# A change to a kernel

A Trainium2 kernel in raw Bass. Each change is traced through the code before it is run; then its result is given, and at the end why.

## The inputs

From the reference program:

~~~python
D_MODEL = 1024
BATCH = 1
SEQ = 256
DEPTH = 2
D_FF = 2816
NORM_EPS = 1e-6
LRU_WIDTH = 512
LRU_HEADS = 8
LRU_HEAD_DIM = LRU_WIDTH // LRU_HEADS
LRU_CONV_WIDTH = 4
LRU_C = 8.0
MLA_HEADS = 8
QK_NOPE_DIM = 64
QK_ROPE_DIM = 32
V_HEAD_DIM = 64
Q_LORA_RANK = 384
KV_LORA_RANK = 256
ROPE_THETA = 10000.0
Q_BLOCK = 128
CONV_CH = 512
CONV_WIDTH = 31
N_BRANCH = 3
IN_A = 2 * LRU_WIDTH
IN_B = Q_LORA_RANK + KV_LORA_RANK + QK_ROPE_DIM
IN_C = 2 * CONV_CH
IN_G = N_BRANCH * D_MODEL
D_IN = IN_A + IN_B + IN_C + IN_G
MAX_POS_OFFSET = 4096
HEAD_DIM = 64
FOX_HEADS = 4
NSA_HEADS = 8
NSA_KV_GROUPS = 2
DIL_HEADS = 4
MIX_WIDTH = (FOX_HEADS + NSA_HEADS + DIL_HEADS) * HEAD_DIM
DIL_PATTERNS = ((128, 1), (512, 4), (2048, 16))
ROPE_THETA_2 = 500000.0
ROPE_DIM = HEAD_DIM // 4
CMP_BLOCK = 32
CMP_STRIDE = 16
CMP_HIDDEN = 4 * HEAD_DIM
SEL_BLOCK = 64
SEL_TOPK = 16
NSA_WINDOW = 512
CONV_WIDTH_2 = 3
RMS_EPS = 1e-6
NEG_INF = -1e30
FORCE_SCORE = 1e9
N_IN = sum(IN_SPLITS)
def setup_inputs(seed=0):
    out = dict(first_inputs(seed))
    for name, value in second_inputs(seed + 1).items():
        if name != "x":
            out[name + "_2"] = value
    return out
def setup_inputs(seed=0):
    import zlib
    import numpy as np
    out = dict(_drawn_inputs(seed))
    spreads = {}
    factors = {'ffn1_norm': 3.328,
     'lru_b_gate': 32.303,
     'q_norm': 8.0,
     'kv_norm': 5.043,
     'conv_ln_g': 2.842,
     'ffn2_norm': 3.959,
     'b_nsa_gate_2': 8.0,
     'cmp_pos_k_2': 4.987,
     'conv_b_2': 4.937,
     'conv_ln_b': 5.925,
     'conv_b_out': 3.657}
    for name, (base, spread) in spreads.items():
        noise = np.random.default_rng([zlib.crc32(name.encode()), seed]).standard_normal(out[name].shape)
        drawn = base * np.exp(spread * noise) if base else spread * noise
        out[name] = __import__('jax').numpy.asarray(drawn.astype(out[name].dtype))
    for name, factor in factors.items():
        out[name] = (out[name] * factor).astype(out[name].dtype)
    return out
~~~

## The kernel

This version passes the check below. Parts that the changes do not touch are left out, as marked.

~~~python
import concourse.bass as bass
from concourse import mybir
from contextlib import ExitStack
import numpy as np
F32 = mybir.dt.float32
F32R = mybir.dt.float32r
I32 = mybir.dt.int32
ACT = mybir.ActivationFunctionType
ALU = mybir.AluOpType
AX = mybir.AxisListType
T = 256
P = 128
D = 1024
KT = D // P
DEPTH = 2
FF = 2816
FT = FF // P
# ... lines 18 to 20 left out
SPLIT_SLOTS = 4
AHEAD = 3
FFN_AHEAD = 4
# ... lines 24 to 27 left out
RAW_UNITS2 = 3
LOG_EXP = "natural_log_exp_and_others"
# ... lines 30 to 48 left out
    at, out = 0, {}
# ... lines 50 to 92 left out
        self.freed_until, main, last, self.before = {"a": 0, "v": 0}, 0, {}, {}
# ... lines 94 to 126 left out
        self.marks, self.last = marks, last
class Signal:
    def __init__(self, sem, per, ahead=0):
        self.sem, self.per, self.ahead = sem, per, ahead
# ... lines 131 to 138 left out
    last = {("lr", 0): ("li", 1), ("uq", 0): ("uq", 1), ("uq", 2): ("uq", 3), ("uk", 0): ("uv", 1)}
# ... lines 140 to 153 left out
VB_COLS = 288
# ... lines 155 to 193 left out
FFN2_AT = len(UNIT_ORDER2)
# ... lines 195 to 208 left out
ALL_UNITS = UNITS1 * DEPTH + UNITS2 * DEPTH
LAYER1_AT = [l * len(UNITS1) for l in range(DEPTH)]
LAYER2_AT = [DEPTH * len(UNITS1) + l * len(UNITS2) for l in range(DEPTH)]
def build(nc, io):
    with ExitStack() as ctx:
        def sbuf(name, shape, dt=F32, stack=ctx):
            return stack.enter_context(nc.sbuf_tensor(name, shape, dt))
        raw = sbuf("raw", [P, RAW_SLOTS, 16 * P])
        w_hi = sbuf("w_hi", [P, SPLIT_SLOTS, 16 * P], F32R)
        w_lo = sbuf("w_lo", [P, SPLIT_SLOTS, 16 * P], F32R)
        x = sbuf("x", [P, KT, T])
        h_hi = sbuf("h_hi", [P, KT, T], F32R)
        h_lo = sbuf("h_lo", [P, KT, T], F32R)
# ... lines 222 to 226 left out
        std = sbuf("std", [P, T])
        rinv = sbuf("rinv", [P, T + 2])
        trig1 = sbuf("trig1", [P, T])
        cos2 = sbuf("cos2", [P, T])
        sin2 = sbuf("sin2", [P, T])
# ... lines 232 to 309 left out
        banks = [ctx.enter_context(nc.psum_tensor(f"bank{b}", [P, 512], F32)) for b in range(8)]
# ... lines 311 to 320 left out
        class Work:
            def __init__(self, tag, steps, *rules):
                self.g = Groups(steps, *rules)
                self.done_sem = signal(f"group_done_{tag}", self.g.marks, ahead=1)
# ... lines 325 to 328 left out
            def done(self, layer, group, more=0):
                return self.done_sem(layer, self.g.mark[group] + more)
# ... lines 331 to 337 left out
            def wait_banks_free(self, pe, layer, groups, taken=()):
# ... lines 339 to 351 left out
            def taken(self, layer, group, more=0):
                who, n = self.g.freer[group]
                return self.freed[who](layer, n + more)
        work1 = Work("1", layer_steps1())
# ... lines 356 to 358 left out
        turned = signal("turned")
        pos_in = signal("pos_in")
        turned2 = signal("turned2")
        trig_ready = signal("trig_ready")
# ... lines 363 to 373 left out
        n1 = Norms("1", 3, 3)
# ... lines 375 to 419 left out
        work2 = Work("2", layer_steps2(), FREER2, FIXED_BANK2)
        stream = Stream(ALL_UNITS, [(work1, l, mark) for l in range(DEPTH) for mark in used_marks1(work1.g.mark)]
                        + [(work2, l, mark) for l in range(DEPTH) for mark in used_marks2(work2.g.mark)])
        n2 = Norms("2", 4, 2)
        consts2_in = signal("consts2_in")
        trig2_ready = signal("trig2_ready")
# ... lines 426 to 457 left out
        def load_unit(sp, s, src, more=0):
            n = stream.units[s] * P
            if s >= RAW_SLOTS:
                sp.wait_ge(stream.lo_ready.sem, more + (s - RAW_SLOTS + 1))
            sp.dma_start(raw[:, s % RAW_SLOTS, 0:n], src).then_inc(stream.raw_full[s % RAW_SLOTS].sem, 16)
        def split_hi(act, s, more=0, half=0):
            n, before = stream.units[s] * P, s - SPLIT_SLOTS
            act.wait_ge(stream.raw_full[s % RAW_SLOTS].sem, half * 16 + 16 * (s // RAW_SLOTS + 1))
            if before >= 0:
                work, l, mark = stream.used[before]
                act.wait_ge(*work.done_sem(l, more + mark))
            act.activation(w_hi[:, s % SPLIT_SLOTS, 0:n], raw[:, s % RAW_SLOTS, 0:n], ACT.Copy).then_inc(stream.hi_ready.sem, 1)
        def split_lo(dve, s, more=0):
            n = stream.units[s] * P
            dve.wait_ge(stream.hi_ready.sem, more + (s + 1))
            dve.tensor_tensor(w_lo[:, s % SPLIT_SLOTS, 0:n], raw[:, s % RAW_SLOTS, 0:n],
                              w_hi[:, s % SPLIT_SLOTS, 0:n].bitcast(F32), ALU.subtract).then_inc(stream.lo_ready.sem, 1)
        def weights_ready(pe, s, more=0):
            pe.wait_ge(stream.lo_ready.sem, more + (s + 1))
        class Splitter:
            def __init__(self, one, units):
                self.one, self.next, self.units = one, 0, units
            def until(self, s):
                while self.next <= min(s, self.units - 1):
                    self.one(self.next)
                    self.next += 1
        def product(pe, out, s, block, x_hi, x_lo, start, stop, skip=False):
            hi = w_hi[:, s % SPLIT_SLOTS, block * P:block * P + P]
            lo = w_lo[:, s % SPLIT_SLOTS, block * P:block * P + P]
            pe.matmul(out, hi, x_hi, start=start, stop=False, skip_group_check=skip)
            pe.matmul(out, hi, x_lo, start=False, stop=False, skip_group_check=skip)
            return pe.matmul(out, lo, x_hi, start=False, stop=stop, skip_group_check=skip)
        def first_products(pe, nm, work, l, m, groups, stat):
            outs = [(work.out(g)[:, half * T:half * T + T], s, half) for g, s in groups for half in range(2)]
            for k in range(KT):
                pe.wait_ge(*nm.h_hi_ready(l, KT * m + k + 1))
                for out, s, half in outs:
                    at = slice((half * KT + k) * P, (half * KT + k + 1) * P)
                    pe.matmul(out, w_hi[:, s % SPLIT_SLOTS, at], h_hi[:, k], start=k == 0 and half == 0, stop=False,
                              skip_group_check=half == 1)
                    pe.matmul(out, w_lo[:, s % SPLIT_SLOTS, at], h_hi[:, k], start=False, stop=False, skip_group_check=half == 1)
            stat()
            for n, (out, s, half) in enumerate(outs):
                for k in range(KT):
                    if n == 0:
                        pe.wait_ge(*nm.h_ready(l, KT * m + k + 1))
                    at = slice((half * KT + k) * P, (half * KT + k + 1) * P)
                    last = pe.matmul(out, w_hi[:, s % SPLIT_SLOTS, at], h_lo[:, k], start=False, stop=k == KT - 1,
                                     skip_group_check=half == 1)
                if half:
                    last.then_inc(work.done_sem.sem, 1)
        def by_tiles(pe, work, l, groups, tile_ready, tile_used=None, stat_after=None, stat=None):
            outs = [(work.out(g)[:, half * T:half * T + T], s, half) for g, s in groups for half in range(2)]
            for k in range(KT):
                pe.wait_ge(*tile_ready(k))
                for n, (out, s, half) in enumerate(outs):
                    at = slice((half * KT + k) * P, (half * KT + k + 1) * P)
                    skip = half == 1
                    pe.matmul(out, w_hi[:, s % SPLIT_SLOTS, at], h_hi[:, k], start=k == 0 and half == 0, stop=False, skip_group_check=skip)
                    pe.matmul(out, w_hi[:, s % SPLIT_SLOTS, at], h_lo[:, k], start=False, stop=False, skip_group_check=skip)
                    last = pe.matmul(out, w_lo[:, s % SPLIT_SLOTS, at], h_hi[:, k], start=False, stop=k == KT - 1, skip_group_check=skip)
                    if k == KT - 1 and half:
                        last.then_inc(work.done_sem.sem, 1)
                if tile_used is not None and k < KT - 1:
# ... lines 522 to 524 left out
        def tokens_product(pe, out, s, at, width, x_hi, x_lo, start, stop):
            hi = w_hi[:, s % SPLIT_SLOTS, at:at + width]
            lo = w_lo[:, s % SPLIT_SLOTS, at:at + width]
# ... lines 528 to 530 left out
        def norm_pe(pe, work, nm, l, n, tokens=False):
            pe.wait_ge(*nm.sq_summed(l, KT * n + KT))
            pe.wait_ge(*work.bank_free(l, ("stat", n)))
            bank = work.out(("stat", n))
            last_sq = sq[:, (KT - 1) % 2]
            pe.matmul(bank[:, 0:T], ones, acc[:], start=True, stop=False)
            pe.wait_ge(*nm.sq_ready(l, KT * n + KT))
            last = pe.matmul(bank[:, 0:T], ones, last_sq, start=False, stop=True)
            if tokens:
                for q in range(2):
# ... lines 541 to 548 stand in the diff
            act.activation(into[:, 0:width], into[:, 0:width], ACT.Exp, scale=-0.5).then_inc(nm.std_ready.sem, 1)
        def gain1(l, n, t):
            return const[:, bass.ds(t + (CONST["gain1"] + KT * (3 * l + n)), 1)]
        def gain2(l, m, t):
            return const[:, bass.ds(t + (CONST["gain2"] + KT * (2 * l + m)), 1)]
        def raw_high(act, nm, t, gain):
            act.activation(h_hi[:, t], x[:, t], ACT.Identity, scale=gain).then_inc(nm.h_hi_ready.sem, 1)
        def raw_low(dve, nm, l, m, t, gain):
            dve.wait_ge(*nm.h_hi_ready(l, t + (KT * m + 1)))
            dve.scalar_tensor_tensor(h_lo[:, t], x[:, t], gain, h_hi[:, t].bitcast(F32), ALU.mult,
                                     ALU.subtract).then_inc(nm.h_ready.sem, 1)
        def scale_x(pool, nm, l, std_at):
# ... lines 561 to 568 stand in the diff
        def true_low(dve, nm, l, gain):
            for t in range(KT):
                dve.wait_ge(*nm.true_hi_ready(l, t + 1))
                dve.scalar_tensor_tensor(h_lo[:, t], scr[:, t], gain(t), h_hi[:, t].bitcast(F32), ALU.mult,
                                         ALU.subtract).then_inc(nm.true_ready.sem, 1)
        def square(act, nm, l, k, src, parity):
            act.wait_ge(*nm.sq_summed(l, k - 2))
            act.activation(sq[:, parity], src, ACT.Square).then_inc(nm.sq_ready.sem, 1)
        def sum_squares(pool, nm, l, first_k):
            pool.drain()
            pool.wait_ge(*nm.sq_ready(l, first_k + 1))
            pool.tensor_tensor(acc[:], sq[:, 0], sq[:, 1], ALU.add).then_inc(nm.sq_summed.sem, 2)
            for t in range(2, KT - 1):
                pool.drain()
                pool.wait_ge(*nm.sq_ready(l, first_k + t))
                pool.tensor_tensor(acc[:], acc[:], sq[:, t % 2], ALU.add).then_inc(nm.sq_summed.sem, 2 if t == KT - 2 else 1)
        def by_r(n):
            return rinv[:, 0:T].unsqueeze(1).to_broadcast([P, n, T])
        def halves(ap):
            return ap.rearrange("p (a t) -> p a t", t=T)
        def ffn_pe(pe, work, nm, l, w, at, n, m, hidden, raw_units):
            up, down = f"up{w}", f"down{w}"
            def up_unit(j, more):
                s = at + j
                weights_ready(pe, s, more)
                out = banks[j % 4]
                for half in range(2):
                    for k in range(KT):
# ... lines 597 to 604 stand in the diff
                norm_pe(pe, work, nm, l, n)
                weights_ready(pe, at + 2)
                by_tiles(pe, work, l, [((up, 2), at + 2)], raw_ready, nm.raw_used)
                weights_ready(pe, at + 3)
                by_tiles(pe, work, l, [((up, 3), at + 3)], lambda k: nm.true_ready(l, k + 1))
                with pe.Fori(0, 4) as it:
                    for u in range(4):
                        pe.wait_ge(*work.taken(l, (up, 0), it * 4 + u))
                        up_unit(4 + u, it * 4)
                for j in range(20, FT):
# ... lines 615 to 621 stand in the diff
                        up_unit(2 + u, it * 4)
# ... lines 623 to 629 stand in the diff
                        weights_ready(pe, s, it * 4)
                        pe.wait_ge(*hidden(l, w * FT + (half + 1) * HALF - 3 * half))
                        for b in range(HALF):
                            k = half * HALF + b
                            if k >= FT - 3:
                                pe.wait_ge(*hidden(l, w * FT + k + 1))
                            last = product(pe, banks[2 + g][:, 0:T], s, b, hid_hi[:, k], hid_lo[:, k],
                                           k == 0, k == FT - 1)
                        last.then_inc(work.done_sem.sem, 1)
        def ffn_act(act, l, w, at, then, split):
            up, down, work = f"up{w}", f"down{w}", work1
            def gated(j, more, parity, split_next):
                act.wait_ge(*work.taken(l, (up, 0), more + j))
                act.activation(scaled[:, parity, 0:T], scaled[:, parity, 0:T], ACT.Silu).then_inc(silu_ready.sem, 1)
                split_next()
                act.wait_ge(*hid_made(l, more + (w * FT + j + 1)))
                act.activation(hid_hi[:, more + j], hid[:, parity], ACT.Copy).then_inc(hid_hi_ready.sem, 1)
            with act.Fori(0, 4) as it:
                for u in range(4):
                    gated(u, it * 4, u % 2, lambda: split_hi(act, at + u + FFN_AHEAD, it * 4, it * 2))
# ... lines 650 to 655 stand in the diff
                act.wait_ge(*work.taken(l, (down, 0), more + t))
                square(act, n1, l2, more + (KT * n2_ + t + 1), x[:, more + t], t % 2)
                raw_high(act, n1, more + t, gain1(l2, n2_, more + t))
            with act.Fori(0, 3) as it:
                for g in range(2):
                    split_hi(act, base + 2 * g, it * 4, it * 2)
# ... lines 662 to 671 stand in the diff
                bank = banks[j % 4]
                dve.wait_ge(*work.done(l, (up, 0), more + j))
                dve.tensor_tensor(halves(scaled[:, parity]), halves(bank[:, :]), by_r(2),
                                  ALU.mult).then_inc(work.freed["v"].sem, 1)
                if before:
                    low_part(j - 1, more)
                dve.wait_ge(*silu_ready(l, more + (w * FT + j + 1)))
# ... lines 679 to 685 left out
            dve.wait_ge(*n1.std_ready(l, n + 1))
            for j in range(2):
                gated(j, 0, j % 2, lambda: split.until(at + j + FFN_AHEAD), j > 0)
            with dve.Fori(0, 4) as it:
                for u in range(2, 6):
                    gated(u, it * 4, u % 2, lambda: split_lo(dve, at + u + FFN_AHEAD, it * 4))
            split.next = at + 18 + FFN_AHEAD
            for j in range(18, FT):
                gated(j, 0, j % 2, lambda: split.until(at + j + FFN_AHEAD))
            low_part(FT - 1, 0)
            base = at + FT + FFN_AHEAD
            l2, n2_ = then
            def residual(t, more):
                dve.wait_ge(*work.done(l, (down, 0), more * 2 + 2 * t))
                dve.scalar_tensor_tensor(x[:, more + t], banks[2 + t % 2][:, 0:T], 0.5, x[:, more + t], ALU.mult,
                                         ALU.add).then_inc(work.freed["v"].sem, 1)
            with dve.Fori(0, 3) as it:
                for g in range(2):
                    split_lo(dve, base + 2 * g, it * 4)
                    residual(g, it * 2)
# ... lines 706 to 716 stand in the diff
            with sp.Fori(0, (count - skip) // 2) as it:
                for u in range(skip, skip + 2):
                    load_unit(sp, at + u, src[it * 2 + u], it * 2)
        def scores_pe(pe, work, l, g, q, k):
            pe.wait_ge(*work.bank_free(l, g))
            out = work.out(g)
            pe.matmul(out[:, 0:P], q[:, 0:P], k[:, 0:P], start=True, stop=True)
            pe.matmul(out[:, P:3 * P], q[:, P:2 * P], k[:, 0:2 * P], start=True, stop=True).then_inc(work.done_sem.sem, 1)
        def transpose_pe(pe, work, l, g, ready, probs, parity):
# ... lines 726 to 729 left out
            last.then_inc(work.done_sem.sem, 1)
        def values_pe(pe, out, v, probs_t, parity, start=True):
            pe.matmul(out, v[0], probs_t[:, parity, 0:T], start=start, stop=False, skip_group_check=not start)
            return pe.matmul(out[:, P:T], v[1], probs_t[:, parity, T:T + P], start=False, stop=True,
                             skip_group_check=not start)
# ... lines 735 to 751 left out
        def softmax_dve_sums(dve, row, parity, ready, signal_, gates=None):
# ... lines 753 to 755 left out
            if gates is not None:
# ... lines 757 to 772 left out
        def mixer1_pe(pe, l):
            work, at1 = work1, LAYER1_AT[l] + MIX1_AT
# ... lines 775 to 780 left out
            for kind, i in STEPS1[3:]:
# ... lines 782 to 784 left out
                if kind in ("stat_lat", "stat_mu", "stat_ln"):
                    if kind == "stat_lat":
                        pe.wait_ge(*work.taken(l, ("pb", 2)))
# ... lines 788 to 799 left out
                    last.then_inc(work.done_sem.sem, 1)
                    continue
                if kind == "S":
                    pe.wait_ge(*q_ready(l, i // 2 + 1))
                    if i == 0:
                        pe.wait_ge(*key_rope_ready(l, 1))
                        pe.wait_ge(*work.taken(l, ("uk", 1)))
# ... lines 807 to 811 left out
                if kind == "V":
                    pe.wait_ge(*work.taken(l, ("T", 2 * i + 1)))
                    pe.wait_ge(*work.bank_free(l, g))
                    if i == 0:
                        pe.wait_ge(*work.taken(l, ("uv", 1)))
# ... lines 817 to 820 left out
                    last.then_inc(work.done_sem.sem, 1)
# ... lines 822 to 867 left out
                last.then_inc(work.done_sem.sem, 1)
# ... lines 869 to 871 left out
        def mixer1_act(act, l, split):
            work, at1 = work1, LAYER1_AT[l] + MIX1_AT
            for kind, i in EVAC1:
# ... lines 875 to 910 left out
                elif kind == "pc":
                    act.wait_ge(*work.done(l, g))
                    if i >= 2:
                        act.wait_ge(*work.taken(l, ("pc", i - 2)))
                    act.activation(gate[:, i % 2], out[:, T:2 * T], ACT.Sigmoid, bias=col("b_pc", 4 + i)).then_inc(sig_ready.sem, 1)
                elif kind == "pa":
                    if i < RAW_UNITS1:
                        act.wait_ge(*work.taken(l, g))
# ... lines 919 to 938 left out
                elif kind in ("lr", "li"):
                    act.wait_ge(*work.done(l, g))
                    into, bias = (r_g, "lru_br") if kind == "lr" else (i_g, "lru_bi")
# ... lines 942 to 984 left out
                elif kind == "stat_ln":
# ... lines 986 to 989 left out
                    act.activation(std[:], std[:], ACT.Exp, scale=-0.5).then_inc(ln_std.sem, 1)
# ... lines 991 to 1036 left out
        def mixer1_dve(dve, l, split):
# ... lines 1038 to 1059 left out
            for kind, i in EVAC1:
# ... lines 1061 to 1064 left out
                if kind == "pa":
# ... lines 1066 to 1079 left out
                    if i < RAW_UNITS1:
                        dve.wait_ge(*work.done(l, g))
                        dve.tensor_tensor(pad_r[:, i, LRU_TAPS - 1:], out[:, 0:T], rinv[:, 0:T], ALU.mult)
                        dve.tensor_tensor(gelu[:, i], out[:, T:2 * T], rinv[:, 0:T], ALU.mult).then_inc(work.freed_sem(g), 1)
                        dve.wait_ge(*pa_ready(l, i + 1))
                    else:
                        dve.wait_ge(*work.taken(l, g))
# ... lines 1087 to 1111 left out
                elif kind == "stat_lat":
                    split.until(at1 + UNIT_OF["pc", 0] + AHEAD)
                    dve.wait_ge(*lat_std(l, 1))
                    for t in range(5):
                        gain = col("q_norm", t) if t < 3 else col("kv_norm", t - 3)
# ... lines 1117 to 1123 left out
                elif kind == "pc":
# ... lines 1125 to 1127 left out
                    if i == 1:
                        dve.tensor_tensor(rope_t[64:96, 0, 0:T], key_pe[64:96], trig1[64:96], ALU.mult)
                        dve.tensor_tensor(rope_t[64:96, 1, 0:T], key_pe[96:128], trig1[96:128], ALU.mult).then_inc(key_terms.sem, 1)
# ... lines 1131 to 1157 left out
                elif kind in ("A", "B", "C"):
# ... lines 1159 to 1166 left out
                    if kind == "C":
                        if i:
                            low_merged(i - 1)
                        dve.wait_ge(*work.taken(l, g))
# ... lines 1171 to 1185 left out
                elif kind == "stat_mu":
                    dve.wait_ge(*work.done(l, g))
                    dve.tensor_scalar(std[:], out[:, 0:T], 1.0 / 512, None, ALU.mult).then_inc(work.freed_sem(g), 1)
# ... lines 1189 to 1227 left out
        def mixer2_pe(pe, l):
# ... lines 1229 to 1234 left out
            for kind, i in STEPS2[2:]:
# ... lines 1236 to 1256 left out
                elif kind in ("va", "vb"):
                    s = at2 + UNIT_OF2[kind, 0]
                    weights_ready(pe, s + 1)
                    width = 512 if kind == "va" else VB_COLS
# ... lines 1261 to 1310 left out
                elif kind in ("V", "W"):
                    what, _, e = HEADS2[i]
                    values = head2(i)[3]
                    into = out[64 * e:64 * e + 64, 0:T]
                    more = what == "win"
                    pe.matmul(into, values[0], probs_t2[:, i % 2, 0:T], start=not more, stop=False, skip_group_check=more)
                    last = pe.matmul(into[:, P:T], values[1], probs_t2[:, i % 2, T:T + P], start=False, stop=True,
                                     skip_group_check=more)
# ... lines 1319 to 1322 left out
                elif kind in ("K", "O"):
                    if kind == "K" or i == 0:
                        pe.wait_ge(*o2_split(l, O_NEEDS[i if kind == "K" else KT - 1]))
                    for t in range(KT) if kind == "K" else O2_UNITS[i]:
                        for j in [i] if kind == "K" else [KT - 2, KT - 1]:
                            k, half, s = O_ORDER[j], t % 2, at2 + UNIT_OF2["O", t // 2]
                            at = slice((half * KT + k) * P, (half * KT + k + 1) * P)
                            into, hi, lo = banks[t // 2][:, half * T:half * T + T], w_hi[:, s % SPLIT_SLOTS, at], w_lo[:, s % SPLIT_SLOTS, at]
# ... lines 1331 to 1334 left out
                last.then_inc(work.done_sem.sem, 1)
# ... lines 1336 to 1343 left out
        def mixer2_act(act, l, split):
            work, at2 = work2, LAYER2_AT[l]
            for kind, i in STEPS2:
# ... lines 1347 to 1368 left out
                elif kind == "va":
                    act.activation(v2a[:, i], out[:, :], ACT.Identity, scale=rinv[:, T + i:T + i + 1]).then_inc(work.freed_sem(g), 1)
# ... lines 1371 to 1373 left out
                elif kind == "vb":
                    act.activation(v2b[:, i], out[:, 0:VB_COLS], ACT.Identity,
                                   scale=rinv[:, T + i:T + i + 1]).then_inc(work.freed_sem(g), 1)
# ... lines 1377 to 1412 left out
        def mixer2_dve(dve, l, split):
# ... lines 1414 to 1425 left out
            dve.wait_ge(*n2.std_ready(l, 1))
            for kind, i in STEPS2:
# ... lines 1428 to 1439 left out
                if kind == "R":
                    tiles = ROTATED[i]
                    n, width = len(tiles), len(tiles) * T
                    part = feat[:, tiles[0]:tiles[0] + n]
# ... lines 1444 to 1447 left out
                    dve.tensor_tensor(rot, out[:, 0:width].rearrange("p (a t) -> p a t", t=T), wide(sin2), ALU.mult).then_inc(work.freed_sem(g), 1)
                    dve.tensor_tensor(part, part, wide(cos2), ALU.mult)
                    dve.drain()
                    dve.tensor_tensor(part, part, rot, ALU.add).then_inc(rotated.sem, 1)
# ... lines 1452 to 1467 left out
                elif g == ("vb", 1):
                    dve.wait_ge(*work.taken(l, g))
                    bias = v2("b_nsa", width=24).unsqueeze(1).to_broadcast([P, 2, 24])
                    dve.tensor_tensor(gates2[:], v2b[:, :, 256:280], bias, ALU.add).then_inc(gate_sums.sem, 1)
                elif kind == "ct":
                    dve.wait_ge(*work.taken(l, g))
# ... lines 1474 to 1476 left out
                elif kind == "c2":
                    dve.wait_ge(*work.taken(l, g))
# ... lines 1479 to 1536 left out
                elif kind == "O":
                    for half, t in enumerate(O2_UNITS[i]):
                        dve.wait_ge(*n2.sq_ready(l, KT + O2_UNITS[i][1] + 1))
# ... lines 1540 to 1545 left out
                elif kind == "J":
                    pair = scr[:, 2 * i:2 * i + 2]
                    dve.wait_ge(*work.taken(l, ("W", 8 * i + 7)))
# ... lines 1549 to 1554 left out
        def post_norm_dve(dve, l, n, low):
            dve.wait_ge(*n2.std_ready(l, n + 1))
            pair = lambda ap, t: ap[:, t:t + 2]
            def normalise(t):
                dve.tensor_tensor(pair(scr, t), pair(scr, t), std[:].unsqueeze(1).to_broadcast([P, 2, T]), ALU.mult)
                dve.drain()
            normalise(0)
            for t in range(0, KT, 2):
# ... lines 1563 to 1565 left out
                if low is not None:
# ... lines 1567 to 1569 left out
        def raw_of_new(act, l, m):
            for t in range(KT):
                act.wait_ge(*x_new(l, m * KT + t + 1))
                raw_high(act, n2, t, gain2(l, m, t))
                square(act, n2, l, KT * 2 * m + t + 1, x[:, t], t % 2)
        def gate_half(j):
            return hid[:, j % 2] if j < RAW_UNITS2 else scaled[:, j % 2, 0:T]
        def ffn2_act(act, l, split):
            up, down, work, at = "up0", "down0", work2, LAYER2_AT[l] + FFN2_AT
# ... lines 1579 to 1583 left out
            def gated(j, more, split_next):
                parity, raw_ = j % 2, j < RAW_UNITS2
                src = scaled[:, parity] if raw_ else banks[j % 4]
# ... lines 1587 to 1589 left out
                act.wait_ge(*(work.taken(l, (up, j)) if raw_ else work.done(l, (up, min(j, 4)), more + max(j - 4, 0))))
# ... lines 1591 to 1596 left out
                act.wait_ge(*(raw_taps_ready(l, j + 1) if raw_ else work.taken(l, (up, 0), more + j)))
                act.activation(silu, silu, ACT.Silu).then_inc(silu2_ready.sem, 1)
            for j in range(4):
                gated(j, 0, lambda: split.until(at + j + FFN_AHEAD))
            with act.Fori(0, 4) as it:
                for u in range(4, 8):
                    gated(u, it * 4, lambda: split_hi(act, at + u + FFN_AHEAD, it * 4, it * 2))
            split.next = at + 20 + FFN_AHEAD
            for j in range(20, FT):
                gated(j, 0, lambda: split.until(at + j + FFN_AHEAD))
            high_part(FT - 1, 0)
            base = at + FT + FFN_AHEAD
            def output(t, more):
                act.wait_ge(*work.done(l, (down, 0), more * 2 + 2 * t))
                square(act, n2, l, more + (KT * 3 + t + 1), banks[2 + t % 2][:, 0:T], t % 2)
                act.activation(scr[:, more + t], banks[2 + t % 2][:, 0:T], ACT.Identity,
                               scale=v2("norm3", more + t)).then_inc(work.freed["a"].sem, 1)
            with act.Fori(0, 3) as it:
                for g in range(2):
                    split_hi(act, base + 2 * g, it * 4, it * 2)
# ... lines 1617 to 1626 stand in the diff
            def low_part(j, more):
                dve.wait_ge(*hid2_hi_ready(l, more + (j + 1)))
                dve.tensor_tensor(hid_lo[:, more + j], hid[:, j % 2], hid_hi[:, more + j].bitcast(F32),
                                  ALU.subtract).then_inc(hid2_ready.sem, 1)
            def gated(j, more, split_next):
                out, parity, silu = banks[j % 4], j % 2, gate_half(j)
                if j < RAW_UNITS2:
                    dve.wait_ge(*work.done(l, (up, j)))
# ... lines 1635 to 1637 left out
                for back in (1, 2):
                    for half, into in enumerate((silu, conv2[:, parity])):
                        part = into[:, back:T]
                        last = dve.scalar_tensor_tensor(part, out[:, half * T:half * T + T - back],
                                                        wcol(more + j, half, 2 - back), part, ALU.mult, ALU.add)
                    if back == 1:
                        dve.drain()
                last.then_inc(raw_taps_ready.sem if j < RAW_UNITS2 else work.freed["v"].sem, 1)
# ... lines 1646 to 1650 left out
            for j in range(4):
                gated(j, 0, lambda: split.until(at + j + FFN_AHEAD))
            with dve.Fori(0, 4) as it:
                for u in range(4, 8):
                    gated(u, it * 4, lambda: split_lo(dve, at + u + FFN_AHEAD, it * 4))
            split.next = at + 20 + FFN_AHEAD
            for j in range(20, FT):
                gated(j, 0, lambda: split.until(at + j + FFN_AHEAD))
            low_part(FT - 1, 0)
            base = at + FT + FFN_AHEAD
            with dve.Fori(0, 3) as it:
# ... lines 1662 to 1668 stand in the diff
            e.drain()
            e.tensor_scalar(whole, table, phase, 1.0 / TWO_PI, ALU.add, ALU.mult)
            e.drain()
            e.tensor_scalar(whole, whole, MAGIC, None, ALU.add)
            e.drain()
            e.tensor_scalar(whole, whole, -MAGIC, None, ALU.add)
            for less in (6.28125, 0.0019350051879882812, 3.019915981956753e-07):
                e.drain()
                e.tensor_scalar(part, whole, -less, None, ALU.mult)
                e.drain()
                e.tensor_tensor(table, table, part, ALU.add)
# ... lines 1680 to 1686 left out
        final_gain = lambda t: gain1(DEPTH, 0, t)
        xv = lambda ap: ap.rearrange("p (k t) -> p k t", k=KT)
        def packed(w, units, at, l, count=1):
# ... lines 1690 to 1692 left out
        block = ctx.enter_context(nc.Block())
        @block.sync
        def _(sp):
            sp.dma_start(x[:], xv(io["x"])).then_inc(x_in.sem, 16)
            sp.dma_start(const[:], io["const"]).then_inc(consts_in.sem, 16)
            for l in range(DEPTH):
# ... lines 1699 to 1712 left out
            for l in range(DEPTH):
                for s in range(FFN2_AT):
                    load_unit(sp, LAYER2_AT[l] + s, packed(io["w2"], UNITS2, s, l)[0])
                    if s == 3:
                        if l == 0:
                            sp.wait_ge(*work1.done(DEPTH - 1, ("down1", KT - 1)))
                            sp.dma_start(const2[:], io["const2"]).then_inc(consts2_in.sem, 16)
                            sp.wait_ge(*vec_free(DEPTH, 0))
# ... lines 1721 to 1723 left out
                load_loop(sp, packed(io["w2"], UNITS2, FFN2_AT, l, FT), LAYER2_AT[l] + FFN2_AT, FT)
                load_loop(sp, packed(io["w2"], UNITS2, FFN2_AT + FT, l, 2 * KT), LAYER2_AT[l] + FFN2_AT + FT, 2 * KT)
            for t in range(0, KT, 2):
                sp.wait_ge(*x_new(DEPTH, t + 2))
                sp.dma_start(xv(io["out"])[:, t:t + 2], x[:, t:t + 2]).then_inc(out_done.sem, 16)
            sp.wait_ge(out_done.sem, 16 * KT // 2)
        @block.tensor
        def _(pe):
            pe.wait_ge(consts_in.sem, 16)
            for l in range(DEPTH):
                ffn_pe(pe, work1, n1, l, 0, LAYER1_AT[l], 0, 0, hid_ready, 0)
                mixer1_pe(pe, l)
                ffn_pe(pe, work1, n1, l, 1, LAYER1_AT[l] + FFN1_AT, 2, 2, hid_ready, 0)
            norm_pe(pe, work1, n1, DEPTH, 0)
            for l in range(DEPTH):
                mixer2_pe(pe, l)
                norm_pe(pe, work2, n2, l, 1)
                ffn_pe(pe, work2, n2, l, 0, LAYER2_AT[l] + FFN2_AT, 2, 1, hid2_ready, RAW_UNITS2)
                norm_pe(pe, work2, n2, l, 3)
# ... lines 1743 to 1753 stand in the diff
                norm_act_root(act, work1, n1, l, 0, rinv)
                act.preload_act_table_set(SILU)
# ... lines 1756 to 1764 stand in the diff
                split.until(at + FFN1_AT + FFN_AHEAD - 1)
# ... lines 1766 to 1789 stand in the diff
            for s in (work1.done_sem, work1.freed["v"], work1.freed["a"], n1.sq_summed, vec_free,
                      work2.done_sem, work2.freed["v"], work2.freed["a"], n2.sq_summed, vec2_free):
                dve.sem_inc(s.sem, s.per)
            dve.wait_ge(consts_in.sem, 16)
            dve.wait_ge(x_in.sem, 16)
            for t in range(KT):
                raw_low(dve, n1, 0, 0, t, gain1(0, 0, t))
            split.until(FFN_AHEAD - 1)
            for l in range(DEPTH):
# ... lines 1799 to 1801 left out
                true_low(dve, n1, l, lambda t: gain1(l, 1, t))
                if l == 0:
                    dve.wait_ge(*trig_ready(0, 1))
                mixer1_dve(dve, l, split)
                dve.drain().then_inc(vec_free.sem, 1)
                split.until(at + FFN1_AT + FFN_AHEAD - 1)
                ffn_dve(dve, l, 1, at + FFN1_AT, 2, (l + 1, 0), split)
            dve.wait_ge(*n1.std_ready(DEPTH, 1))
            for t in range(KT + 2):
                if t < KT:
                    dve.scalar_tensor_tensor(x[:, t], x[:, t], final_gain(t), std[:], ALU.mult, ALU.mult).then_inc(x_new.sem, 1)
# ... lines 1813 to 1818 stand in the diff
                dve.wait_ge(*vec2_full(l, 16))
                mixer2_dve(dve, l, split)
# ... lines 1821 to 1826 stand in the diff
        @block.gpsimd
        def _(pool):
            pool.wait_ge(consts_in.sem, 16)
            sum_squares(pool, n1, 0, 1)
            pool.wait_ge(pos_in.sem, 32)
            pool.tensor_copy(scr[:, 1], pos_i)
            pool.tensor_copy(cos2[:], pos2_i)
            pool.tensor_copy(sin2[:], pos2_i)
            pool.drain()
            rotary(pool, trig1[:], scr[:, 1], whole2, part2, c1("freq1"), c1("phase1"), turned)
            pool.drain()
            rotary(pool, cos2[:], cos2[:], whole2, part2, c1("freq_c"), c1("phase_c"), turned2)
            pool.drain()
            rotary(pool, sin2[:], sin2[:], whole2, part2, c1("freq_s"), c1("phase_s"), turned2)
            for l in range(DEPTH):
                sum_squares(pool, n1, l, KT + 1)
                scale_x(pool, n1, l, 2)
                mixer1_pool(pool, l)
                sum_squares(pool, n1, l, 2 * KT + 1)
                sum_squares(pool, n1, l, 3 * KT + 1)
            for l in range(DEPTH):
                for n in range(4):
                    sum_squares(pool, n2, l, KT * n + 1)
                    if n == 2:
                        scale_x(pool, n2, l, 3)
# ... lines 1852 to 1861 left out
        for half in range(2):
# ... lines 1863 to 1868 left out
def mixer1_units(i, l):
# ... lines 1870 to 1879 left out
    for part in range(2):
# ... lines 1881 to 2030 left out
~~~

## The check

Each version is built for the chip and then run in the instruction-level simulator with its race detector on. The run must end, and the outputs must be finite and agree with the reference within bounds. A version can fail by a data race, a semaphore race, a deadlock, NaN or inf, wrong values, a read of memory that it has not written, or a refusal by the build. The simulator fills memory that was never written with NaN and refuses most reads of bytes that still belong to an earlier tile.

## Change 1, to the kernel above

~~~diff
--- before.py
+++ after.py
@@ -541,8 +541,9 @@
                     pe.matmul(bank[:, T + q:T + q + 1], acc[:, q * P:(q + 1) * P], ones[:, 0:1], start=True, stop=False)
                     last = pe.matmul(bank[:, T + q:T + q + 1], last_sq[:, q * P:(q + 1) * P], ones[:, 0:1], start=False, stop=True)
             last.then_inc(work.done_sem.sem, 1)
-        def norm_act_root(act, work, nm, l, n, into, width=T):
-            act.preload_act_table_set(LOG_EXP)
+        def norm_act_root(act, work, nm, l, n, into, width=T, loaded=False):
+            if not loaded:
+                act.preload_act_table_set(LOG_EXP)
             act.wait_ge(*work.done(l, ("stat", n)))
             act.activation(into[:, 0:width], work.out(("stat", n))[:, 0:width], ACT.Ln, scale=1.0 / D, bias=eps_col)
             act.drain().then_inc(work.freed_sem(("stat", n)), 1)
@@ -561,8 +562,10 @@
             pool.wait_ge(*nm.std_ready(l, std_at))
             for t in range(KT):
                 pool.tensor_tensor(scr[:, t], x[:, t], rinv[:, 0:T], ALU.mult).then_inc(nm.x_scaled.sem, 1)
-        def true_high(act, nm, l, gain, work, last_raw):
+        def true_high(act, nm, l, gain, work, last_raw, beside=None):
             for t in range(KT):
+                if t == KT // 2 and beside is not None:
+                    beside()
                 act.wait_ge(*nm.x_scaled(l, t + 1))
                 act.wait_ge(*(nm.raw_used(l, t + 1) if t < KT - 1 else work.done(l, last_raw)))
                 act.activation(h_hi[:, t], scr[:, t], ACT.Identity, scale=gain(t)).then_inc(nm.true_hi_ready.sem, 1)
@@ -597,8 +600,28 @@
                         last = product(pe, out[:, half * T:half * T + T], s, half * KT + k, h_hi[:, k], h_lo[:, k],
                                        k == 0, k == KT - 1)
                 last.then_inc(work.done_sem.sem, 1)
+            def opening_unit(j):
+                s = at + j
+                pe.wait_ge(stream.hi_ready.sem, s + 1)
+                for half in range(2):
+                    for k in range(KT):
+                        if j == 0 and half == 0:
+                            pe.wait_ge(*nm.h_ready(l, KT * m + k + 1))
+                        out, block = banks[j][:, half * T:half * T + T], slice((half * KT + k) * P, (half * KT + k + 1) * P)
+                        for part in (h_hi, h_lo):
+                            pe.matmul(out, w_hi[:, s % SPLIT_SLOTS, block], part[:, k], start=k == 0 and half == 0 and part is h_hi,
+                                      stop=False, skip_group_check=half == 1)
+                weights_ready(pe, s)
+                for half in range(2):
+                    for k in range(KT - half):
+                        opening_remainder(j, half, k)
+            def opening_remainder(j, half, k):
+                block = slice((half * KT + k) * P, (half * KT + k + 1) * P)
+                return pe.matmul(banks[j][:, half * T:half * T + T], w_lo[:, (at + j) % SPLIT_SLOTS, block], h_hi[:, k], start=False,
+                                 stop=k == KT - 1, skip_group_check=half == 1)
             work.wait_banks_free(pe, l, [(up, j) for j in range(4)])
-            weights_ready(pe, at + 1)
+            if at:
+                weights_ready(pe, at + 1)
             if raw_units:
                 raw_ready = lambda k: nm.h_ready(l, KT * m + k + 1)
                 by_tiles(pe, work, l, [((up, j), at + j) for j in range(2)], raw_ready)
@@ -615,7 +638,14 @@
                     pe.wait_ge(*work.taken(l, (up, j - 4)))
                     up_unit(j, 0)
             else:
-                first_products(pe, nm, work, l, m, [((up, j), at + j) for j in range(2)], lambda: norm_pe(pe, work, nm, l, n))
+                if at:
+                    first_products(pe, nm, work, l, m, [((up, j), at + j) for j in range(2)], lambda: norm_pe(pe, work, nm, l, n))
+                else:
+                    opening_unit(0)
+                    opening_unit(1)
+                    norm_pe(pe, work, nm, l, n)
+                    for j in range(2):
+                        opening_remainder(j, 1, KT - 1).then_inc(work.done_sem.sem, 1)
                 with pe.Fori(0, 5) as it:
                     for u in range(4):
                         pe.wait_ge(*work.taken(l, (up, 0), it * 4 + (2 + u - 4)))
@@ -623,7 +653,7 @@
             with pe.Fori(0, KT // 2) as it:
                 for g in range(2):
                     if work.g.freer[down, 0][0] != "v":
-                        pe.wait_ge(*work.taken(l, (up, FT - 1)))
+                        pe.wait_ge(*work.taken(l, (up, FT - 4 + g)))
                     pe.wait_ge(*work.taken(l, (down, 0), it * 2 + (g - 2)))
                     for half in range(2):
                         s = at + FT + 2 * g + half
@@ -650,6 +680,13 @@
             split.next = at + 16 + FFN_AHEAD
             for j in range(16, FT):
                 gated(j, 0, j % 2, lambda: split.until(at + j + FFN_AHEAD))
+            if l == 0 and w == 0:
+                act.wait_ge(*turned(0, 1))
+                act.activation(trig1[:], trig1[:], ACT.Sin).then_inc(trig_ready.sem, 1)
+            if l == 0 and w == 1:
+                act.wait_ge(*turned2(0, 2))
+                act.activation(cos2[:], cos2[:], ACT.Sin)
+                act.activation(sin2[:], sin2[:], ACT.Sin).then_inc(trig2_ready.sem, 1)
             base = at + FT + FFN_AHEAD
             l2, n2_ = then
             def residual(t, more):
@@ -662,10 +699,14 @@
                     residual(g, it * 2)
                     split_hi(act, base + 2 * g + 1, it * 4, it * 2)
             split.next = base + 12
-            for t in (6, 7):
-                split.until(base + 2 * t)
-                residual(t, 0)
-                split.until(base + 2 * t + 1)
+            split.until(base + 12)
+            residual(6, 0)
+            split.until(base + 13)
+            if l2 == DEPTH:
+                act.preload_act_table_set(LOG_EXP)
+            residual(7, 0)
+            if l2 < DEPTH:
+                split.until(base + 15)
         def ffn_dve(dve, l, w, at, n, then, split):
             up, down, work = f"up{w}", f"down{w}", work1
             def gated(j, more, parity, split_next, before=True):
@@ -706,11 +747,14 @@
                     split_lo(dve, base + 2 * g + 1, it * 4)
                     raw_low(dve, n1, l2, n2_, it * 2 + g, gain1(l2, n2_, it * 2 + g))
             split.next = base + 12
-            for t in (6, 7):
-                split.until(base + 2 * t)
-                residual(t, 0)
-                raw_low(dve, n1, l2, n2_, t, gain1(l2, n2_, t))
-                split.until(base + 2 * t + 1)
+            split.until(base + 12)
+            residual(6, 0)
+            raw_low(dve, n1, l2, n2_, 6, gain1(l2, n2_, 6))
+            split.until(base + 13)
+            residual(7, 0)
+            raw_low(dve, n1, l2, n2_, 7, gain1(l2, n2_, 7))
+            if l2 < DEPTH:
+                split.until(base + 15)
         def load_loop(sp, src, at, count, skip=0):
             for u in range(skip):
                 load_unit(sp, at + u, src[u])
@@ -1617,10 +1661,11 @@
                     output(g, it * 2)
                     split_hi(act, base + 2 * g + 1, it * 4, it * 2)
             split.next = base + 12
-            for t in (6, 7):
-                split.until(base + 2 * t)
-                output(t, 0)
-                split.until(base + 2 * t + 1)
+            split.until(base + 12)
+            output(6, 0)
+            split.until(base + 13)
+            act.preload_act_table_set(LOG_EXP)
+            output(7, 0)
         def ffn2_dve(dve, l, split):
             up, work, at = "up0", work2, LAYER2_AT[l] + FFN2_AT
             wcol = lambda j, half, tap: v2("conv_w", j + tap * 2 * FT + half * FT)
@@ -1662,7 +1707,7 @@
                 for u in range(4):
                     split_lo(dve, base + u, it * 4)
             split.next = base + 12
-            split.until(base + 15)
+            split.until(base + 13)
         MAGIC = 1.5 * 2 ** 23
         def rotary(e, table, pos, whole, part, freq, phase, done):
             e.tensor_scalar(table, pos, freq, None, ALU.mult)
@@ -1743,11 +1788,14 @@
         @block.scalar
         def _(act):
             split = Splitter(lambda s: split_hi(act, s), len(ALL_UNITS))
+            act.preload_act_table_set(LOG_EXP)
             act.wait_ge(consts_in.sem, 16)
             act.wait_ge(x_in.sem, 16)
             for t in range(KT):
+                raw_high(act, n1, t, gain1(0, 0, t))
+            split.until(1)
+            for t in range(KT):
                 square(act, n1, 0, t + 1, x[:, t], t % 2)
-                raw_high(act, n1, t, gain1(0, 0, t))
             for l in range(DEPTH):
                 at = LAYER1_AT[l]
                 split.until(at + FFN_AHEAD - 1)
@@ -1756,9 +1804,6 @@
                 ffn_act(act, l, 0, at, (l, 1), split)
                 norm_act_root(act, work1, n1, l, 1, rinv)
                 true_high(act, n1, l, lambda t: gain1(l, 1, t), work1, ("pa", RAW_UNITS1 - 1))
-                if l == 0:
-                    act.wait_ge(*turned(0, 1))
-                    act.activation(trig1[:], trig1[:], ACT.Sin).then_inc(trig_ready.sem, 1)
                 act.wait_ge(*vec_full(l, 16))
                 mixer1_act(act, l, split)
                 act.drain().then_inc(vec_free.sem, 1)
@@ -1766,24 +1811,23 @@
                 norm_act_root(act, work1, n1, l, 2, rinv)
                 act.preload_act_table_set(SILU)
                 ffn_act(act, l, 1, at + FFN1_AT, (l + 1, 0), split)
-            norm_act_root(act, work1, n1, DEPTH, 0, std)
-            act.wait_ge(*turned2(0, 2))
-            act.activation(cos2[:], cos2[:], ACT.Sin)
-            act.activation(sin2[:], sin2[:], ACT.Sin).then_inc(trig2_ready.sem, 1)
+            norm_act_root(act, work1, n1, DEPTH, 0, std, loaded=True)
             for l in range(DEPTH):
                 raw_of_new(act, l, 0)
-                norm_act_root(act, work2, n2, l, 0, rinv, T + 2)
+                split.until(LAYER2_AT[l] + AHEAD)
+                norm_act_root(act, work2, n2, l, 0, rinv, T + 2, loaded=True)
                 act.wait_ge(*vec2_full(l, 16))
                 mixer2_act(act, l, split)
                 norm_act_root(act, work2, n2, l, 1, std)
                 raw_of_new(act, l, 1)
                 split.until(LAYER2_AT[l] + FFN2_AT + FFN_AHEAD - 1)
                 norm_act_root(act, work2, n2, l, 2, rinv)
-                true_high(act, n2, l, lambda t: gain2(l, 1, t), work2, ("up0", RAW_UNITS2 - 1))
+                true_high(act, n2, l, lambda t: gain2(l, 1, t), work2, ("up0", RAW_UNITS2 - 1),
+                          lambda: split.until(LAYER2_AT[l] + FFN2_AT + FFN_AHEAD))
                 act.preload_act_table_set(SILU)
                 ffn2_act(act, l, split)
                 act.drain().then_inc(vec2_free.sem, 1)
-                norm_act_root(act, work2, n2, l, 3, std)
+                norm_act_root(act, work2, n2, l, 3, std, loaded=True)
         @block.vector
         def _(dve):
             split = Splitter(lambda s: split_lo(dve, s), len(ALL_UNITS))
@@ -1813,6 +1857,7 @@
                 if t >= 2:
                     raw_low(dve, n2, 0, 0, t - 2, gain2(0, 0, t - 2))
             for l in range(DEPTH):
+                split.until(LAYER2_AT[l] + AHEAD)
                 if l == 0:
                     dve.wait_ge(*trig2_ready(0, 1))
                     dve.wait_ge(consts2_in.sem, 16)
@@ -1821,6 +1866,7 @@
                 post_norm_dve(dve, l, 1, lambda t: raw_low(dve, n2, l, 1, t, gain2(l, 1, t)))
                 split.until(LAYER2_AT[l] + FFN2_AT + FFN_AHEAD - 1)
                 true_low(dve, n2, l, lambda t: gain2(l, 1, t))
+                split.until(LAYER2_AT[l] + FFN2_AT + FFN_AHEAD)
                 ffn2_dve(dve, l, split)
                 dve.drain().then_inc(vec2_free.sem, 1)
                 post_norm_dve(dve, l, 3, (lambda t: raw_low(dve, n2, l + 1, 0, t, gain2(l + 1, 0, t))) if l + 1 < DEPTH else None)
~~~

### Trace

1. Hunks in order.
- `norm_act_root`: optional `loaded` skips the table load.
- `true_high`: optional `beside()` before t == 4.
- `ffn_pe`: new `opening_unit` and `opening_remainder` (banks 0 and 1, w_hi/w_lo slots 0 and 1), used where `at` is 0; `weights_ready(at + 1)` becomes conditional.
- Down loop: the wait on (up, FT-1) becomes (up, FT-4+g).
- `ffn_act`: the Sin passes on trig1, cos2 and sin2 move into layer 0.
- Tails of `ffn_act`, `ffn_dve`, `ffn2_act` and `ffn2_dve`: split order changed, early LOG_EXP load added.
- Scalar block: raw_high moved before square, `split.until(1)` between them, Sin passes removed, some `loaded=True`, `split.until(LAYER2_AT[l] + AHEAD)`.
- Vector block: matching `split.until` calls.

2. Opening operands. Can PE read h_hi, h_lo or w_hi too early? For j = 0, half = 0 it waits `nm.h_ready(l, KT*m+k+1)` at each k. `raw_low` raises h_ready only after its own wait on `h_hi_ready`, so both parts are written. The later halves and j = 1 follow all eight waits on the same queue. w_hi is guarded by `pe.wait_ge(stream.hi_ready.sem, s + 1)`: 1 for unit 0, 2 for unit 1. w_lo is guarded by `weights_ready(pe, s)` before the first remainder. The dropped wait on unit 1 is replaced inside `opening_unit(1)`. Closed.

3. Opening sums. Per half and k the terms are hi·h_hi, hi·h_lo and lo·h_hi. The remainder runs k = 0..7 for half 0 and 0..6 for half 1, then `opening_remainder(j, 1, KT - 1)` adds k = 7. All 48 products per unit are present once. Only `k == 0 and half == 0 and part is h_hi` starts. The Trainium skill's PSUM page says a start clears the written bits of the whole 2 KiB bank, so half 1 (columns 256..511) begins by overwriting with bits clear. No second start occurs in that bank, so nothing is lost. `norm_pe` runs between, in the ("stat", n) bank, as `stat()` did between the passes of `first_products`.

4. Count order of done_sem: stat, up 0, up 1, since `norm_pe` increments first and the two remainders after. `first_products` gives the same order. Up 0's increment is on its last reader of w_lo slot 0, so `split_hi` of unit 4, which waits for that mark, cannot overwrite early. The TensorE page says matmuls complete in program order.

5. Does the opening deadlock? ACT: eight raw_high, split 0 and 1, eight squares, split 2 and 3. DVE: eight raw_low, then split_lo 0..3. PE needs hi 1, h_ready 8, lo 1, hi 2, lo 2, then sq_summed. Squares wait only for Pool's sums and DVE's opening `dve.sem_inc(s.sem, s.per)`, and Pool waits only for squares. None waits for PE. Splits 0 and 1 have `before` = -4 and -3, so no done wait applies. Closed.

6. Down loop in the second model. With FT = 22 the up units use `banks[j % 4]`: 18 in bank 2, 19 in bank 3, 20 in bank 0, 21 in bank 1. Down uses `banks[2 + g]`, and FT-4+g is 18 for g = 0, 19 for g = 1. Those are exactly the last up groups of these banks. Is freed["v"] enough when ACT also reads the banks? It is the same release on which `taken(l, (up, j - 4))` reuses a bank; the ACT-to-DVE handover sits in lines 1635 to 1637, which are left out. Hidden tiles 19..21 still have `hidden(l, w*FT+k+1)`. Banks 0 and 1 are next taken under `wait_banks_free`.

7. trig1 earlier. ACT waits `turned(0, 1)` before the down splits. Pool raises it after `sum_squares(pool, n1, 0, 1)` and pos_in, neither needing a down split. Could the pos DMA sit behind loads that need these splits? Its issue line is left out. In the passing code the squares of residual t >= 2 already needed the Pool sums that follow every rotary call, so the requirement moves up only a few units. trig_ready is still awaited by DVE before `mixer1_dve`.

8. cos2 and sin2 move to layer 0, w == 1, after `turned2(0, 2)`. The positions already had to survive in those buffers from the start until the later Sin, so no printed line reuses them. DVE still waits `trig2_ready(0, 1)`.

9. FFN tail numbers: base = at+26; base+12 = at+38 is the next section's unit 0, since 22+16 = 38. Split base+13 needs unit at+35, used by down 6. Splits base+14 and +15 need at+36 and at+37, used by down 7. Down 7's own weights, base+10 and +11, are split in the last Fori trip. ACT's `residual(7, 0)` waits for DVE's release; DVE first does lo of base+13, whose hi ACT issued earlier. No cycle.

10. Deferred units at l2 == DEPTH: Splitter.next is LAYER2_AT[0]+2, and `split.until(LAYER2_AT[l] + AHEAD)` takes units 2 and 3 on both engines. ACT reaches it after `raw_of_new`, which needs x_new, all eight raised by DVE before its own until. SP loads units 0..3 before the `if s == 3` waits. At l = 1 the FFN2 tail stops at base+13 and the same line resumes. On the last layer `min(s, self.units - 1)` makes it empty.

11. `beside` splits unit FFN2+4, whose slot last held unit FFN2+0. That needs (up, 0) done, which PE raises in the first `by_tiles`, before the stat already awaited by `norm_act_root`. Its raw slot needs lo of at most unit FFN2+3, done by DVE before `true_low`. DVE's matching `until` follows `true_low`; the first gated until(at+4) becomes empty, then 5, 6, 7, and the Fori starts at at+8. Counts agree.

12. Tables with `loaded=True`. n1 DEPTH: LOG_EXP before `residual(7, 0)`, then Square and Identity. n2 n = 0 at l = 0: after that root, with Identity, Square and Copy. n = 3: loaded before `output(7, 0)`. n = 0 at l = 1: follows n = 3. The Trainium skill's ScalarE page says cheap functions such as copy and identity appear in every set, so Ln and Exp still find LOG_EXP. The Sin passes are all in layer 0, well before these.

13. Forecast: no fault is found on printed lines. The riskiest new access is PE's read of w_hi before the low part exists, closed by `pe.wait_ge(stream.hi_ready.sem, s + 1)`; next is down's bank reuse, closed by FT-4+g naming the same bank. The residual doubt lies in the unseen position of the pos DMA. The version should pass.

Verdict before the run: it passes the check (chance of passing: 87 in 100).

### Result

The version passed the check. It also gave the right result on a Trainium2 chip.

## Why change 1 passed

A near version read memory that it had not written, or went out of bounds:

~~~text
RuntimeError: Attempt to read data for psum tensor bank7 (id: 8) accessed memory that's uninitialized
~~~

From that version to this one:

~~~diff
--- before.py
+++ after.py
@@ -614,9 +614,10 @@
                 weights_ready(pe, s)
                 for half in range(2):
-                    for k in range(KT):
-                        out, block = banks[j][:, half * T:half * T + T], slice((half * KT + k) * P, (half * KT + k + 1) * P)
-                        last = pe.matmul(out, w_lo[:, s % SPLIT_SLOTS, block], h_hi[:, k], start=False, stop=k == KT - 1,
-                                         skip_group_check=half == 1)
-                last.then_inc(work.done_sem.sem, 1)
+                    for k in range(KT - half):
+                        opening_remainder(j, half, k)
+            def opening_remainder(j, half, k):
+                block = slice((half * KT + k) * P, (half * KT + k + 1) * P)
+                return pe.matmul(banks[j][:, half * T:half * T + T], w_lo[:, (at + j) % SPLIT_SLOTS, block], h_hi[:, k], start=False,
+                                 stop=k == KT - 1, skip_group_check=half == 1)
             work.wait_banks_free(pe, l, [(up, j) for j in range(4)])
             if at:
@@ -644,4 +645,6 @@
                     opening_unit(1)
                     norm_pe(pe, work, nm, l, n)
+                    for j in range(2):
+                        opening_remainder(j, 1, KT - 1).then_inc(work.done_sem.sem, 1)
                 with pe.Fori(0, 5) as it:
                     for u in range(4):
~~~

The weakest place is the counting of `work.done_sem`: one semaphore serves every group, so a waiter identifies its group only by position in the count. `norm_act_root` does `act.wait_ge(*work.done(l, ("stat", n)))` and then reads `work.out(("stat", n))`. In `first_products`, `stat()` comes before the units' increments, so the stat group counts first.

In the near version `opening_unit` ended with `last.then_inc(work.done_sem.sem, 1)`, ahead of `norm_pe`. Unit 0's increment could then meet ACT's stat wait before any matmul had written the stat bank. The message, an uninitialized read of bank7, fits that; that bank7 is the stat bank is likely, since its assignment is not printed.

This version holds back only the last product of each unit. `opening_unit` stops at `range(KT - half)`, `norm_pe(pe, work, nm, l, n)` increments, and then `opening_remainder(j, 1, KT - 1).then_inc(work.done_sem.sem, 1)` counts units 0 and 1. The order is again stat, up 0, up 1, with all 48 products per unit present. The Trainium skill's TensorE page says matmuls complete in program order, so the count follows issue order. The rule that a count names a group by its order comes from the code.

The trace in hindsight. Step 4 decided it: it gave the order stat, up 0, up 1 and matched it to `first_products`, which is exactly what the near version broke. It did not name the ACT read that a wrong order would release, and step 13 ranked the w_hi read as the riskiest instead.

Step 5 is false in "Pool waits only for squares": Pool first does `pool.wait_ge(consts_in.sem, 16)`. No cycle follows.

Step 10 is false in "On the last layer `min(s, self.units - 1)` makes it empty": at l = 1 the line `split.until(LAYER2_AT[l] + AHEAD)` still takes units 2 and 3; the clamp empties the final base+12 and base+13.

Step 7 is too broad in "before the down splits": `gated` has already split the first four down units, at+22 to at+25, when ACT reaches `act.wait_ge(*turned(0, 1))`; only those from `base` on come after it. Nothing follows from this.

Steps 6 and 7 rested partly on left-out lines. The pass settles, for this run, the position DMA and the bank handover.

To carry over. When a matmul group is reordered around another that increments the same counting semaphore, check that the increments still come in the order the waiters' marks assume, not only that each operand is ready.
